# A change to a kernel

A Trainium2 kernel in Tile. Each change is traced through the code before it is run; then its result is given, and at the end why.

## The inputs

From the reference program:

~~~python
D_MODEL = 1024
BATCH = 1
SEQ = 512
DEPTH = 2
CHUNK = 64
N_EVEN = (DEPTH + 1) // 2
N_ODD = DEPTH // 2
EPS = 1e-6
POOL_WINDOWS = (2, 4, 8, 16)
POOL_GROUP = D_MODEL // 8
POOL_WIDTH = POOL_GROUP * len(POOL_WINDOWS)
SC_WIDTH = D_MODEL // 2
SC_GROUPS = 8
CONV_WIDTH = 3
AB_IN = POOL_WIDTH + 3 * SC_WIDTH
AB_OUT = POOL_WIDTH + SC_WIDTH
GLA_HEADS = 4
GLA_DK = D_MODEL // 2
GLA_DV = D_MODEL
GLA_HK = GLA_DK // GLA_HEADS
GLA_HV = GLA_DV // GLA_HEADS
GLA_RANK = 16
GLA_TAU = 16.0
GLA_IN = 2 * GLA_DK + 2 * GLA_DV + GLA_RANK
D_FF = 2816
kernel_name = "hybrid_pool_shortconv_gla_convffn"
_drawn_inputs = setup_inputs
def setup_inputs(seed: int = 0) -> dict:
    key = jax.random.key(seed)
    ks = jax.random.split(key, 24)
    nrm = jax.random.normal
    f = jnp.float32
    return {
        "x": nrm(ks[0], (BATCH, SEQ, D_MODEL), f),
        "mix_norm": 1.0 + 0.02 * nrm(ks[1], (DEPTH, D_MODEL), f),
        "ffn_norm": 1.0 + 0.02 * nrm(ks[2], (DEPTH, D_MODEL), f),
        "ab_w_in": nrm(ks[3], (N_EVEN, D_MODEL, AB_IN), f) * D_MODEL ** -0.5,
        "pool_w": nrm(ks[4], (N_EVEN, len(POOL_WINDOWS), POOL_GROUP, POOL_GROUP), f) * POOL_GROUP ** -0.5,
        "pool_b": 0.02 * nrm(ks[5], (N_EVEN, POOL_WIDTH), f),
        "pool_scale": 1.0 + 0.02 * nrm(ks[6], (N_EVEN, POOL_WIDTH), f),
        "sc_conv_w": nrm(ks[7], (N_EVEN, CONV_WIDTH, SC_WIDTH), f) * CONV_WIDTH ** -0.5,
        "sc_conv_b": 0.02 * nrm(ks[8], (N_EVEN, SC_WIDTH), f),
        "ab_w_out": nrm(ks[9], (N_EVEN, AB_OUT, D_MODEL), f) * AB_OUT ** -0.5,
        "gla_w_in": nrm(ks[10], (N_ODD, D_MODEL, GLA_IN), f) * D_MODEL ** -0.5,
        "gla_w_g2": nrm(ks[11], (N_ODD, GLA_RANK, GLA_DK), f) * GLA_RANK ** -0.5,
        "gla_b_g": 0.1 * nrm(ks[12], (N_ODD, GLA_DK), f),
        "gla_norm": 1.0 + 0.02 * nrm(ks[13], (N_ODD, GLA_HV), f),
        "gla_w_out": nrm(ks[14], (N_ODD, GLA_DV, D_MODEL), f) * GLA_DV ** -0.5,
        "ffn_w_up": nrm(ks[15], (DEPTH, D_MODEL, 2 * D_FF), f) * D_MODEL ** -0.5,
        "ffn_conv_w": nrm(ks[16], (DEPTH, CONV_WIDTH, D_FF), f) * CONV_WIDTH ** -0.5,
        "ffn_conv_b": 0.02 * nrm(ks[17], (DEPTH, D_FF), f),
        "ffn_w_down": nrm(ks[18], (DEPTH, D_FF, D_MODEL), f) * D_FF ** -0.5,
        "final_norm": 1.0 + 0.02 * nrm(ks[19], (D_MODEL,), f),
    }
def setup_inputs(seed=0):
    import zlib
    import numpy as np
    out = dict(_drawn_inputs(seed))
    spreads = {}
    factors = {'ffn_norm': 2.883,
     'pool_b': 3.753,
     'pool_scale': 4.369,
     'sc_conv_b': 4.108,
     'gla_b_g': 3.266,
     'gla_norm': 6.956,
     'ffn_conv_b': 4.32,
     'final_norm': 2.848}
    for name, (base, spread) in spreads.items():
        noise = np.random.default_rng([zlib.crc32(name.encode()), seed]).standard_normal(out[name].shape)
        drawn = base * np.exp(spread * noise) if base else spread * noise
        out[name] = __import__('jax').numpy.asarray(drawn.astype(out[name].dtype))
    for name, factor in factors.items():
        out[name] = (out[name] * factor).astype(out[name].dtype)
    return out
~~~

## The kernel

This version passes the check below. Parts that the changes do not touch are left out, as marked.

~~~python
from contextlib import ExitStack
import concourse.bass as bass
import concourse.tile as tile
from concourse import mybir
from concourse._compat import with_exitstack
F32 = mybir.dt.float32
F32R = mybir.dt.float32r
I32 = mybir.dt.int32
AF = mybir.ActivationFunctionType
ALU = mybir.AluOpType
P = 128
T = 512
D = 1024
KD = D // P
DFF = 2816
NF = DFF // P
WINDOWS = (2, 4, 8, 16)
CHUNK = 64
NCH = T // CHUNK
NTT = T // P
HEADS = 4
EPS = 1e-6
VG = 1040
RANK = 16
STACK = 96
VG_COLS = (272, 256, 256, 256)
VG_K = ((3, 3, 2), (4, 4), (4, 4), (4, 4))
WBLK = 1024
WPITCH = WBLK + 64
SKEW = 19
VG_SKEW = 48
# ... lines 32 to 37 stand in the diff
TILE_ORDER = (0, 4, 1, 5, 2, 6, 3, 7)
UNIT = 1.364
MM = 0.2272
PAIR = 7 * UNIT
PLAIN = 8 * UNIT
NORM = 0.46
PE_AT = {"p1": 0, "p2": 1, "p6": 3, "p5": 5, "p7": 6, "p4": 9, "p3": 11}
LEFT = {
    "p1": ("a1", 0), "p2": ("a1", 1), "p6": ("s2", 0), "p5": ("s31p", 1), "p7": ("s31p", 0), "p4": ("a2", 1),
    "p3": ("a2", 0),
}
DOWN_SEVEN = ("p1", "p2", "p6", "p5", "p7", "p3", "p4")
PE_AT_FIRST = {"p1": 0, "p2": 1, "p3": 2, "p6": 3, "p5": 4, "p7": 7, "p4": 9}
PE_AT_LAST = {"p1": 0, "p2": 1, "p6": 3, "p5": 5, "p7": 6, "p3": 7, "p4": 8}
NPLAIN = NF - KD
DOWN_K = (7, 7)
DOWN_AT = (0, 7)
NDOWN = 6
QUEUED = range(0)
COLS = {}
_n = 0
for _name, _w in (
    ("mix0", 8), ("mix1", 8), ("ffn0", 8), ("ffn1", 8), ("fin", 8),
    ("pool_b", 4), ("pool_scale", 4), ("sc_w", 12), ("sc_b", 4),
    ("b_g", 4), ("gnorm", 2),
    ("fw0", 66), ("fw1", 66), ("fb0", 22), ("fb1", 22),
):
    COLS[_name] = _n
# ... lines 66 to 72 stand in the diff
    big = ctx.enter_context(tc.tile_pool(name="big", bufs=NBIG))
    wp = ctx.enter_context(tc.tile_pool(name="wp", bufs=3))
    wsp = ctx.enter_context(tc.tile_pool(name="wsp", bufs=4))
    hp = ctx.enter_context(tc.tile_pool(name="hp", bufs=2))
    sp = ctx.enter_context(tc.tile_pool(name="sp", bufs=2))
    ps = ctx.enter_context(tc.tile_pool(name="ps", bufs=8, space=bass.MemoryType.PSUM))
    def slot(dt=F32, name="s"):
        return big.tile([P, T], dt, tag="s", name=name)
    stage = {}
    def open_stage(name, bufs=NSIDE):
        if "stack" in stage:
            stage["stack"].close()
        stage["stack"] = ctx.enter_context(ExitStack())
        stage[name] = stage["stack"].enter_context(tc.tile_pool(name=name, bufs=bufs))
    def side(dt=F32, name="s"):
        return stage["side"].tile([P, T], dt, tag="s", name=name)
    open_stage("side")
    def half(name):
        return hp.tile([P, H], F32, tag="h", name=name)
    def bank(name="ps"):
        return ps.tile([P, T], F32, tag="ps", name=name)
    xall = cp.tile([P, KD * T], F32, tag="x", name="xall")
    x3 = xall.rearrange("p (k t) -> p k t", k=KD)
    x = [xall[:, k * T : (k + 1) * T] for k in range(KD)]
    xh = [cp.tile([P, T], F32R, tag=f"xh{k}", name=f"xh{k}") for k in range(KD)]
    xl = [cp.tile([P, T], F32R, tag=f"xl{k}", name=f"xl{k}") for k in range(KD)]
    colt = cp.tile([P, NCOLS], F32, tag="cols", name="colt")
# ... lines 100 to 130 stand in the diff
    ones_r = cp.tile([P, P], F32R, tag="ones_r", name="ones_r")
    V.tensor_copy(ones_r, ones)
    sp.tile([P, 48], F32, tag="gap", name="gap", bufs=1)
    warm_in = sp.tile([P, 1], F32, tag="warm", name="warm_in", bufs=1)
    S.activation(warm_in, ones[:, 0:1], AF.Abs_reciprocal_sqrt)
    warm = ps.tile([P, T], F32, tag="ps", name="warm")
    def warm_up(n):
        for i in range(n):
            PE.matmul(warm[:, :P], ones, ones, start=True, stop=True)
    warm_up(9)
    eps_t = cp.tile([P, 1], F32, tag="eps", name="eps_t")
    V.memset(eps_t, EPS)
    half3 = cp.tile([P, 1], F32, tag="half3", name="half3")
    V.memset(half3, 1.5)
    ident = cp.tile([P, P], F32, tag="ident", name="ident")
    G.memset(ident, 1.0)
    G.affine_select(ident, ident, [[-1, P]], ALU.is_equal, 0.0, base=0, channel_multiplier=1)
    inv = cp.tile([P, 16], F32, tag="inv", name="inv")
    for t in range(16):
        G.memset(inv[:, t : t + 1], 1.0 / (t + 1))
    def f32(ap):
        return ap.bitcast(F32)
    def split(hi, lo, src):
        S.activation(hi, src, AF.Copy)
        V.tensor_tensor(lo, src, f32(hi), ALU.subtract)
    def down_blocks():
# ... lines 157 to 163 stand in the diff
                yield w_ab[b], KD, P
        for j in TILE_ORDER:
            yield w_abo[j], KD, P
        for l in range(2):
            for j, k0, kt in down_blocks():
                yield w_dn[l, j, :, k0 * P : (k0 + kt) * P], kt, P, SKEW * (l == 1 and j == KD - 1)
            if l == 0:
                off = 0
                for n, ks in zip(VG_COLS, VG_K):
                    for kt in ks:
                        yield w_vg[:, off : off + kt * n], kt, n, VG_SKEW
                        off += kt * n
                for i in range(8):
                    yield w_r[i], KD, P
                for j in TILE_ORDER:
                    yield w_go[j], KD, P
    NBLOCKS = sum(1 for _ in weight_order())
    order = weight_order()
    ready = []
    loads = []
    fetched = [0]
    def fetch_steps():
        src, kt, n, *skew = next(order)
        fetched[0] += 1
        m = kt * n
        h0 = skew[0] if skew else 0
        raw = wp.tile([P, WBLK], F32, tag="raw", name="raw")[:, :m]
        loads.append(nc.sync.dma_start(raw, src).ins)
        parts = []
        def high():
            parts.append(wsp.tile([P, WPITCH], F32R, tag="hi", name="hi")[:, h0 : h0 + m])
            S.activation(parts[0], raw, AF.Copy)
        def low():
            parts.append(wsp.tile([P, WPITCH], F32R, tag="lo", name="lo")[:, h0 : h0 + m])
            V.tensor_tensor(parts[1], raw, f32(parts[0]), ALU.subtract)
            ready.append([t.rearrange("p (k n) -> p k n", k=kt) for t in parts])
        return high, low
    def fetch():
        high, low = fetch_steps()
        high()
        low()
    def ensure(n):
        while fetched[0] < n:
            fetch()
    def weights():
        while len(ready) <= AHEAD and fetched[0] < NBLOCKS:
            fetch()
        return ready.pop(0)
    pending = []
    done = [0]
    def after(n, fn):
        pending.append((done[0] + n, fn))
    def tick():
        done[0] += 1
        due = [p for p in pending if p[0] <= done[0]]
        for p in due:
            pending.remove(p)
        for p in due:
            p[1]()
    def accumulate(out, wh, wl, ah, al, first=True, last=True, step=None, cut=0, loose=False):
        n = len(ah)
        if cut:
            accumulate(out, wh, wl, ah[:cut], al[:cut], first, False)
            accumulate(out, wh[:, cut:, :], wl[:, cut:, :], ah[cut:], al[cut:], False, last)
            return
        for i, (w, a) in enumerate(((wh, ah), (wh, al), (wl, ah))):
            for k in range(n):
                PE.matmul(
                    out, w[:, k, :], a[k], start=first and i == 0 and k == 0, stop=last and i == 2 and k == n - 1,
# ... lines 233 to 236 left out
    def project(rhs_h, rhs_l, fl, advance=True, cut=0):
        h, l = weights()
        o = bank(fl)
# ... lines 240 to 243 left out
    def pre_split(k, gname):
        done = S.activation(xh[k], x[k], AF.Copy, scale=col(gname, k))
        V.scalar_tensor_tensor(xl[k], x[k], col(gname, k), f32(xh[k]), ALU.mult, ALU.subtract)
        return done.ins
    def square_acc(k, acc, ts=slice(0, T)):
        if k == 0 and ts.start == 0:
            S.activation(acc[:, ts], x[0][:, ts], AF.Square)
            return
        sq = slot(name="sq")
        S.activation(sq[:, ts], x[k][:, ts], AF.Square)
        V.tensor_tensor(acc[:, ts], acc[:, ts], sq[:, ts], ALU.add)
# ... lines 255 to 265 left out
    def norm_wide(acc, width, name="rs"):
# ... lines 267 to 269 left out
        def totals():
            b.append(bank("ss"))
            PE.matmul(b[0], ones_r, ah, start=True, stop=False)
            PE.matmul(b[0], ones_r, al, start=False, stop=True)
        return rs, (
            lambda: S.activation(ah, acc, AF.Copy),
            lambda: V.tensor_tensor(al, acc, f32(ah), ALU.subtract),
# ... lines 277 to 283 left out
    def spread_small(y, n):
        b = bank("bc")[:, : n * P]
        for c in range(n):
            PE.matmul(
# ... lines 288 to 290 left out
    def sums(acc, c0=0, n=NTT):
        b = bank("ss")
        for c in range(n):
            PE.matmul(b[:, c : c + 1], acc[:, (c0 + c) * P : (c0 + c + 1) * P], ones[:, 0:1], start=True, stop=True)
        return b
    def norm_rows(acc, first, second):
        y4 = sp.tile([P, NTT], F32, tag="y4", name="y4")
        rs = slot(name="rs")
        after(first, lambda: rsqrt_small(y4, sums(acc)[:, :NTT], NTT, D))
        after(second, lambda: S.activation(rs, spread_small(y4, NTT), AF.Copy))
        return y4, rs
    def conv_steps(u, wname, bname, j, nj):
        acc = []
        def tap(i):
            if i == 0:
                acc.append(slot(name="cacc"))
                S.activation(acc[0], u, AF.Identity, bias=col(bname, j), scale=col(wname, 2 * nj + j))
            else:
                a = acc[0][:, i:]
                V.scalar_tensor_tensor(a, u[:, : T - i], col(wname, (2 - i) * nj + j), a, ALU.mult, ALU.add)
            return acc[0]
# ... lines 312 to 319 left out
    lo_t, hi_t = slice(0, H), slice(H, T)
    k1, k2 = range(HK), range(HK, KD)
    def mix_parts(i, gname, minus_gain):
# ... lines 323 to 326 left out
        def first_sum():
# ... lines 328 to 331 left out
            V.tensor_tensor(m["t"][0][:, lo_t], xg[:, lo_t], xg[:, hi_t], ALU.subtract)
        def sums():
# ... lines 334 to 339 left out
            V.scalar_tensor_tensor(ta[:, hi_t], x2[:, hi_t], gain, xg[:, hi_t], ALU.mult, ALU.subtract)
# ... lines 341 to 345 left out
        def low():
            parts = {}
            for n in (1, 0):
                lo = slot(F32R, "tl")
                V.tensor_tensor(lo, m["t"][n], f32(m["h"][n]), ALU.subtract)
# ... lines 351 to 353 left out
    def operands(mixed):
        def of_x(ks, ts):
            return [xh[k][:, ts] for k in ks], [xl[k][:, ts] for k in ks]
# ... lines 357 to 364 left out
    def at(t, fn):
        events.append((t, len(events), fn))
    planned = (mybir.EngineType.PE, mybir.EngineType.DVE, mybir.EngineType.Activation)
    tail = {}
    def run_plan():
        steps = sorted(events, key=lambda e: e[:2])
        events.clear()
        with tc.manual_schedule(engines=set(planned)):
            for n, (_, _, fn) in enumerate(steps):
# ... lines 374 to 387 left out
    def seven_weights(src, base, pool, sums, behind=False, lead=None, later=0.0, queued=False):
        w = {}
        def load_sum():
            s31 = w["s31"] = stage[pool].tile([P, WBLK], F32, tag="sum", name="s31", bufs=sums)
            part = src[:, None, D : D + QUARTER].broadcast_to([P, 2, QUARTER])
            nc.sync.dma_start(s31.rearrange("p (a n) -> p a n", a=2), part)
        def add_sum():
            part = src.rearrange("p (a n) -> p a n", a=4)[:, 0:4:3, :]
            with tc.issue_after(last_queued[-1]) if last_queued else ExitStack():
                G.dma_start(w["s31"].rearrange("p (a n) -> p a n", a=2), part, accum_op=ALU.add)
            last_queued.clear()
        def load_left():
            w["raw", 0] = wp.tile([P, WBLK], F32, tag="raw", name="raw")
            nc.sync.dma_start(w["raw", 0], src[:, :D])
        def load_right():
            w["raw", 1] = wp.tile([P, WBLK], F32, tag="raw", name="raw")
            nc.sync.dma_start(w["raw", 1][:, QUARTER:], src[:, D + QUARTER :])
        def tiles(kind, wide):
            if wide:
                return wsp.tile([P, WPITCH], F32R, tag=kind, name=kind)[:, SKEW : SKEW + WBLK]
            tag, bufs = "s" + kind[0], 2 if pool == "up" else 1
            return stage[pool].tile([P, T + 64], F32R, tag=tag, name=tag, bufs=bufs)[:, SKEW : SKEW + T]
        def high(name, src, wide=True):
            h = tiles("hi", wide)
            S.activation(h, src(), AF.Copy)
            w[name] = (h, src)
        def low(name, wide=True):
            h, src = w[name]
            lo = tiles("lo", wide)
            V.tensor_tensor(lo, src(), f32(h), ALU.subtract)
            w[name] = (h, lo)
        def queued_low(name):
            h, src = w[name]
            lo = tiles("lo", True)
            S.activation(lo, f32(h), AF.Copy, scale=-1.0)
            last_queued.append(G.dma_start(lo, src(), accum_op=ALU.add).ins)
            w[name] = (h, lo)
        def s2_sum():
            s2 = w["raw", 1][:, :QUARTER]
            V.scalar_tensor_tensor(
                s2, w["s31"][:, QUARTER:], -1.0, w["raw", 0][:, :QUARTER], ALU.mult, ALU.subtract
            )
        def s4_sum():
            s2 = w["raw", 1][:, :QUARTER]
            V.tensor_tensor(s2, w["raw", 0][:, QUARTER:], s2, ALU.subtract)
# ... lines 433 to 437 left out
        steps = (
            (lambda: high("a1", lambda: w["raw", 0])), (lambda: low("a1")), (lambda: high("s31p", lambda: w["s31"])),
            s2_sum, (lambda: high("s2", lambda: w["raw", 1][:, :QUARTER], False)), (lambda: low("s2", False)),
            s4_sum, (lambda: high("a2", lambda: w["raw", 1])), (lambda: (queued_low if queued else low)("s31p")), (lambda: low("a2")),
        )
        when = (-6.75, -4.35, -2.7, -2.4, -1.65, -0.95, -0.3, 1.55, 1.5, 3.3)
        if pool == "up":
            when = (*when[:7], *((2.2, 1.5, 4.4) if lead is not None else (0.4, 1.5, 3.3)))
        if pool == "gla":
            when = (*when[:7], 4.4, 1.5, 5.3)
        if lead is not None and lead < 2:
            when = ((-9.5, -7.6, 2.6, -8.3, -7.0, -6.0, -5.3, -4.5, 4.3, -2.6), (-3.9, -1.9, -1.2, -2.4, -1.65, -0.95, -0.3, 2.4, 1.5, 4.6))[lead]
        if queued:
            when = (*when[:2], -3.7, *when[3:8], -2.6, when[9])
        at(base - (18.0 if lead == 0 else 15.4), load_left)
        at(base - (13.0 if lead == 0 else 9.7), load_right)
        for n, (t, step) in enumerate(zip(when, steps)):
            at(base + t + ((0, 0, 1.2, 1.2, 0.6, 0.6)[lead or 0] if 3 <= n <= 6 else later if n == 0 else 0.0), step)
        return w
    def seven_product(w, b, ops, name, out, first, ts, only=None, low_last=False):
        if out not in b:
            b[out] = bank("st" + out)
        piece, side = LEFT[name]
        ks = [slice(side * QUARTER + k * P, side * QUARTER + (k + 1) * P) for k in range(HK)]
        h, lo = w[piece]
        ah, al = ops[name]()
        for i in range(3) if only is None else (only,):
            wt, a = ((h, ah), (lo, ah), (h, al))[i] if low_last else ((h, ah), (h, al), (lo, ah))[i]
            for k in range(HK):
                PE.matmul(
                    b[out][:, ts], wt[:, ks[k]], a[k],
                    start=first and i == 0 and k == 0, stop=i == 2 and k == HK - 1,
# ... lines 470 to 475 left out
    def mix_out(name, gname, acc, lead, fetched):
# ... lines 477 to 481 left out
        def part(n, ks, first, last):
            if first:
                o[n] = (bank(name), *ready.pop(0))
            out, h, lo = o[n]
            accumulate(out, h[:, ks, :], lo[:, ks, :], y_h[ks], y_l[ks], first, last, loose=True)
        for ks, first in ((slice(0, 6), True), (slice(6, KD), False)):
            for n in range(lead):
                at(t, lambda n=n, ks=ks, first=first: part(n, ks, first, not first))
                t += 3 * (ks.stop - ks.start) * MM
                ends[n] = t
        for n in range(lead, KD):
            at(t, lambda n=n: part(n, slice(0, KD), True, True))
# ... lines 494 to 500 left out
        def outputs(n, j, e):
            def low():
                V.scalar_tensor_tensor(xl[j], x[j], col(gname, j), f32(xh[j]), ALU.mult, ALU.subtract)
            def square():
                sq[n] = acc if n == 0 else slot(name="sq")
                S.activation(sq[n], x[j], AF.Square)
                if 0 < n < KD - 1 and n != 2:
                    G.dma_start(acc if n % 2 else sq[2], sq[n], accum_op=ALU.add)
            def add_square():
                V.tensor_tensor(acc, acc, sq[2], ALU.add)
                V.tensor_tensor(acc, acc, sq[n], ALU.add)
            at(e + 0.1, lambda: V.tensor_tensor(x[j], o[n][0], x[j], ALU.add))
            at(e + 0.9, lambda: S.activation(xh[j], x[j], AF.Copy, scale=col(gname, j)))
# ... lines 514 to 529 left out
        for n, j in enumerate(TILE_ORDER):
            outputs(n, j, ends[n])
        return mixed
    def ffn(l, acc, mixed, finish, ahead, halves_last=False):
        rs, norm = norm_wide(acc, D)
# ... lines 535 to 548 left out
        def seven(j, base):
            b, q = {}, {}
            w = seven_weights(w_up[l, j], base, "up", 3, j <= 3, j if j < 6 else None, 0.8 if j in (2, 6, 7) else 0.0, j in QUEUED)
# ... lines 552 to 563 left out
            def u_high():
                q["u"] = slot(name="u")
                V.scalar_tensor_tensor(q["u"][:, hi_t], b["yz"][:, hi_t], -1.0, q["k3"], ALU.mult, ALU.subtract)
            def u_scaled():
                V.tensor_tensor(q["u"], q["u"], rs, ALU.mult)
            for name, out, first, ts in (
                ("p1", "x", True, lo_t), ("p2", "yz", True, lo_t), ("p6", "x", False, lo_t), ("p5", "yz", False, hi_t),
                ("p7", "x", False, lo_t), ("p4", "x", False, lo_t), ("p3", "yz", False, hi_t),
            ):
                apart = j in (0, NF - 1)
                if apart and name == "p3":
                    out, first = "w", True
                when = PE_AT_FIRST if j == 0 else PE_AT_LAST if j == NF - 1 else PE_AT
                t = base + when[name] * UNIT + (NORM if j == 0 and when[name] > 4 else 0.0)
                for i in range(3) if j == 0 and name in ("p2", "p3") else (None,):
                    wait = 1.5 * UNIT if (name, i) == ("p2", 2) else (i or 0) * UNIT / 3
                    at(t + wait, lambda a=(name, out, first, ts, i, j == 0 and name in ("p2", "p3")): product(*a))
# ... lines 581 to 585 left out
            after = base + PAIR + (NORM + 1.6 if j == 0 else NORM + 0.5 if j == 1 else 0.0)
            at(after + 4.1, lambda: S.activation(q["u"][:, lo_t], b["x"][:, :H], AF.Copy, scale=-1.0))
            at(after + 4.5, u_scaled)
            conv_at(j, after, q)
            at(after + 10.4, lambda: V.tensor_tensor(q["k"], b["yz"], q["k"], ALU.add))
            if apart:
                hi_k = lambda: q["k"][:, hi_t]
                at(after + 10.5, lambda: V.tensor_tensor(hi_k(), b["w"][:, hi_t], hi_k(), ALU.add))
            at(after + 12.3, lambda: V.tensor_tensor(q["a"], q["k"], q["a"], ALU.mult))
        mh, ml = [], []
        def split_m():
            j = len(mh)
            pool = stage["dn"] if j < NDOWN // 2 else big
            mh.append(pool.tile([P, T], F32R, tag="s", name="mh"))
            ml.append(pool.tile([P, T], F32R, tag="s", name="ml"))
            split(mh[j], ml[j], ms[j])
        mixed_m = {}
        def mix_m(i, t):
# ... lines 604 to 614 left out
            def sums():
                m1, m2 = ms[NPLAIN + i], ms[NPLAIN + HK + i]
                V.tensor_tensor(m1[:, lo_t], m1[:, lo_t], m1[:, hi_t], ALU.subtract)
                V.tensor_tensor(m1[:, hi_t], m2[:, hi_t], m1[:, hi_t], ALU.subtract)
                V.tensor_tensor(m2[:, hi_t], m1[:, lo_t], m2[:, hi_t], ALU.add)
                V.tensor_tensor(m2[:, lo_t], m2[:, hi_t], m2[:, lo_t], ALU.subtract)
            def ta_part():
                split(xh[i], xl[i], ms[NPLAIN + i])
                mixed_m["p5", i] = xh[i][:, lo_t], xl[i][:, lo_t]
                mixed_m["p7", i] = xh[i][:, hi_t], xl[i][:, hi_t]
            def tb_part():
                h, lo = xh[HK + i], xl[HK + i]
# ... lines 627 to 634 left out
        for t, part in zip((5.9, 6.3, 7.99 * UNIT, 11.5, 12.0, 12.7, 13.4, 14.1), norm):
            at(t, part)
# ... lines 637 to 652 left out
        def down(j, k0, kt):
            h, lo = ready.pop(0)
            first = j not in o
            if j not in o:
                o[j] = bank("dn")
            accumulate(o[j], h, lo, mh[k0 : k0 + kt], ml[k0 : k0 + kt], first, k0 + kt == NPLAIN, loose=True)
        def down_half(half, k0, kt):
            if half == 0:
                late[k0] = ready.pop(0)
            h, lo = late[k0]
            ts = slice(half * H, half * H + H)
            if k0 == 0:
                o["half"] = bank("dn")
            accumulate(
                o["half"][:, :H], h, lo,
                [m[:, ts] for m in mh[k0 : k0 + kt]], [m[:, ts] for m in ml[k0 : k0 + kt]],
                k0 == 0, k0 + kt == NPLAIN, step=tick,
            )
        def down_seven(p, base):
            w = seven_weights(w_ds[l, p], base, "dn", 2)
            b, q = {}, {}
            def product(name):
# ... lines 675 to 678 left out
                out, first, ts = {
# ... lines 680 to 683 left out
                seven_product(w, b, ops, name, out, first, ts)
# ... lines 685 to 690 left out
            for n, name in enumerate(DOWN_SEVEN):
# ... lines 692 to 699 left out
        def add_x(j, out, ts=slice(0, T)):
            V.tensor_tensor(out, out, rs[:, ts], ALU.mult)
            V.tensor_tensor(x[j][:, ts], out, x[j][:, ts], ALU.add)
        def add_left(p):
            kk = parts[p]["kk"]
            V.tensor_tensor(kk, o[2 * p], kk, ALU.add)
            add_x(2 * p, kk)
        def add_right(p):
            uu = parts[p]["uu"]
            V.tensor_tensor(uu, o[2 * p + 1], uu, ALU.subtract)
            add_x(2 * p + 1, uu)
        def early_right(p):
            j = 2 * p + 1
            q = parts[p]
            V.tensor_tensor(q["uu"], q["uu"], rs, ALU.mult)
            V.tensor_tensor(x[j], x[j], q["uu"], ALU.subtract)
        t = base + 9 * UNIT
        blocks = list(down_blocks())
        parts = {}
        def plain_down(j):
            nonlocal t
            while blocks and (blocks[0][0] == j or (j == 0 and blocks[0][0] < 4)):
                jj, k0, kt = blocks.pop(0)
                first = t < base + 9.5 * UNIT
                block(t - 16.0, t - (9.3 if first else 6.0), t - (7.0 if first else 4.5))
                if halves_last and jj == KD - 1:
                    at(t, lambda a=(0, k0, kt): down_half(*a))
                    t += 1.5 * kt * MM
                else:
                    at(t, lambda a=(jj, k0, kt): down(*a))
                    t += 3 * kt * MM
        def sevens(p):
            nonlocal t
            parts[p] = down_seven(p, t)
            t += 7 * UNIT
        def done_left(p):
            at(t + 0.3, lambda: add_left(p))
            at(t + 2.3, lambda: finish(2 * p))
        def done_right(p, t):
            at(t, lambda: add_right(p))
            at(t + 2.4, lambda: finish(2 * p + 1))
        plain_down(0)
        for p in range(HK):
            sevens(p)
            done_left(p)
            if p < HK - 1:
                done_right(p, t + 3 * NPLAIN * MM + 0.3)
            elif halves_last:
                at(t + 0.5, lambda: early_right(p))
            else:
                for j in range(KD - 2):
                    at(t + 0.5 + 1.5 * j, lambda j=j: pre_split(j, "mix1"))
            plain_down(HK + p)
        if halves_last:
            at(t, lambda: add_x(KD - 1, o["half"][:, :H], lo_t))
            at(t, lambda: finish(KD - 1, 0))
            for k0, kt in zip(DOWN_AT, DOWN_K):
                at(t, lambda a=(1, k0, kt): down_half(*a))
                t += 1.5 * kt * MM
            at(t, lambda: add_x(KD - 1, o["half"][:, :H], hi_t))
            at(t, lambda: finish(KD - 1, 1))
        else:
            done_right(HK - 1, t + 0.3)
        for i in range(ahead):
# ... lines 764 to 800 stand in the diff
        for k in range(KD):
            square_acc(k, acc)
    y_h = [slot(F32R, "yh") for _ in range(8)]
    y_l = [slot(F32R, "yl") for _ in range(8)]
    rs, norm = norm_wide(acc, D)
    for step in norm[:2]:
        step()
    def first_norm():
        for step in norm[2:]:
            step()
    after(2, first_norm)
    def pool_front(g, win, pu):
        u = slot(name="pu")
        V.tensor_tensor(u, pu, rs, ALU.mult)
        cur, sh = u, 1
        while sh < win:
            nxt = slot(name="pt")
            S.activation(nxt[:, :sh], cur[:, :sh], AF.Copy)
            V.tensor_tensor(nxt[:, sh:], cur[:, sh:], cur[:, : T - sh], ALU.add)
            cur, sh = nxt, sh * 2
        p = side(name="pp")
        V.scalar_tensor_tensor(p, cur, 1.0 / win, u, ALU.mult, ALU.subtract)
        V.tensor_tensor(p[:, :win], cur[:, :win], inv[:, :win], ALU.mult)
        V.tensor_tensor(p[:, :win], p[:, :win], u[:, :win], ALU.subtract)
        ph = side(F32R, "ph")
        pl = side(F32R, "pl")
        split(ph, pl, p)
        after(3 + 2 * g, lambda: pool_back(g, ph, pl))
    def pool_back(g, ph, pl):
        o = bank("po")
        PE.matmul(o, pw_h[:, g, :], ph, start=True, stop=False)
        PE.matmul(o, pw_h[:, g, :], pl, start=False, stop=False)
        PE.matmul(o, pw_l[:, g, :], ph, start=False, stop=True)
        ya = slot(name="ya")
        V.tensor_scalar(ya, o, col("pool_b", g), col("pool_scale", g), ALU.add, ALU.mult)
        split(y_h[g], y_l[g], ya)
# ... lines 837 to 843 stand in the diff
    pw_l = pw_l.rearrange("p (k n) -> p k n", k=4)
    for g, win in enumerate(WINDOWS):
        pool_front(g, win, pus[g])
    for j in range(4):
        pc = project(xh, xl, "pc")
        px = project(xh, xl, "px")
        c = scaled(pc, rs, "u")
        d = scaled(px, rs, "v")
        V.tensor_tensor(c, c, d, ALU.mult)
        a = conv3(c, "sc_w", "sc_b", j, 4)
        pb = project(xh, xl, "pb")
        b = scaled(pb, rs, "v")
        V.tensor_tensor(b, b, a, ALU.mult)
        split(y_h[4 + j], y_l[4 + j], b)
    acc = slot(name="acc")
    open_stage("up")
    mixed = mix_out("abo", "ffn0", acc, 1, 1)
    total = []
    def down_out(j):
        if not total:
            total.append(slot(name="acc"))
        if j >= KD - 2:
            pre_split(j, "mix1")
        square_acc(j, total[0])
    ffn(0, acc, mixed, down_out, 2)
    acc = total[0]
    starts = slot(name="starts")
    G.memset(starts, 1.0)
    for c in range(NCH):
        G.memset(starts[:, c * CHUNK : c * CHUNK + 1], 0.0)
    maskf = slot(name="maskf")
    G.memset(maskf, 1.0)
    mask3 = maskf.rearrange("p (a c) -> p a c", a=NTT)
    G.affine_select(mask3, mask3, [[0, NTT], [1, P]], ALU.is_ge, 0.0, base=0, channel_multiplier=-1)
    mask = slot(I32, "mask")
    att_t = [slot(name="att") for i in range(2)]
    for i in range(2):
        G.memset(att_t[i], 0.0)
    open_stage("gla")
    def v_tile(c):
        return slot(name="vt") if c == NTT - 1 else stage["gla"].tile([P, T], F32, tag="v", name="vt", bufs=NSIDE - 2)
    vtok = [[v_tile(c) for _ in range(2)] for c in range(NTT)]
    gl = [sp.tile([P, STACK], F32, tag="gl", name="gl", bufs=4) for _ in range(NTT)]
    for c in range(NTT):
        G.memset(gl[c], 0.0)
    def vcols(c, a, n):
        return vtok[c][a // T][:, a % T : a % T + n]
    y4 = sp.tile([P, NTT], F32, tag="y4", name="y4")
    rs = slot(name="rs")
    g2_raw = slot(name="g2")[:STACK, :]
    nc.sync.dma_start(g2_raw, w_g2)
    g2 = slot(F32R, "g2s")[:STACK, :]
    glT = slot(F32R, "glT")[:STACK, :]
    heads = [{} for _ in range(HEADS)]
    sil = [None] * 8
    y_h, y_l = [None] * 8, [None] * 8
    def g2_split():
        S.activation(g2, g2_raw, AF.Copy)
        V.tensor_tensor(g2[64:STACK, :], g2_raw[64:STACK, :], f32(g2[64:STACK, :]), ALU.subtract)
    def low_rank():
        gb = bank("glT")
        for c in range(NTT):
            PE.transpose(gb[:STACK, c * P : (c + 1) * P], gl[c], ident)
        S.activation(glT, gb[:STACK, :], AF.Copy)
        V.tensor_tensor(glT[32:64, :], gb[32:64, :], f32(glT[32:64, :]), ALU.subtract)
    def gate_logits(h):
        zb = bank("z")
        PE.matmul(zb, g2[:, h * P : (h + 1) * P], glT, start=True, stop=True)
# ... lines 912 to 922 left out
    def log_gate3(h):
        e, z = heads[h].pop("e"), heads[h].pop("z")
        V.scalar_tensor_tensor(z, z, 0.0, e, ALU.min, ALU.subtract)
        bc = heads[h]["bc"] = slot(name="bc")
        V.tensor_tensor_scan(bc, starts, z, 0.0, ALU.mult, ALU.add)
    def decays(h):
# ... lines 929 to 931 left out
        V.tensor_tensor(
# ... lines 933 to 935 left out
            ALU.subtract,
# ... lines 937 to 946 left out
    def v_chunk(b, n, k0, kt):
        if k0 == 0:
            v_banks[b] = [bank(f"vg{c}") for c in range(NTT)]
        o = v_banks[b]
        h, lo = ready.pop(0)
        for c in range(NTT):
            cs = slice(c * P, (c + 1) * P)
            for k in range(kt):
                kk = k0 + k
                PE.matmul(o[c][:, :n], xh[kk][:, cs], h[:, k, :], start=kk == 0, stop=False)
                PE.matmul(o[c][:, :n], xl[kk][:, cs], h[:, k, :], start=False, stop=False)
                PE.matmul(o[c][:, :n], xh[kk][:, cs], lo[:, k, :], start=False, stop=kk == KD - 1)
# ... lines 959 to 990 left out
    def scores(h):
        q = heads[h]
        ab = q["ab"] = bank("att")
        for p in range(NTT):
            both = slice(p * P, (p + 1) * P)
            PE.matmul(ab[:, both], q["k"][:, both], q["q"][:, both], start=True, stop=True)
        for p in range(NTT):
            both = slice(p * P, (p + 1) * P)
            od = slice(p * P + CHUNK, (p + 1) * P)
            PE.matmul(ab[:, od], q["ka"][:, both], q["q"][:, od], start=True, stop=True)
        tb = q["tb"] = bank("kot")
        for p in range(NTT - 1):
            cs = slice(p * P, (p + 1) * P)
            PE.transpose(tb[:, cs], q["kb"][:, cs], ident)
# ... lines 1005 to 1012 left out
    def kv(h):
        q = heads[h]
        kvb = [bank("kv") for _ in range(2)]
        q["kv"] = [kvb[p // 2][:, (p % 2) * 256 : (p % 2) * 256 + 256] for p in range(NTT - 1)]
        for p in range(NTT - 1):
            PE.matmul(
# ... lines 1019 to 1027 left out
    def outputs(h):
# ... lines 1029 to 1031 left out
        for e in range(2):
            o = bank("o")
            for p in range(NTT):
                cs = slice(p * P, (p + 1) * P)
                PE.matmul(o[:, cs], vcols(p, h * 256 + e * P, P), att[:, cs], start=True, stop=p == 0)
                if p:
                    PE.matmul(o[:, cs], q["st"][p][:, e * P : (e + 1) * P], q["q2"][:, cs], start=False, stop=True)
            q["o"].append(o)
    def squares_of(h, t):
        q = heads[h]
        def raw():
# ... lines 1043 to 1048 left out
        at(t, raw)
# ... lines 1050 to 1053 left out
    def out_norm(h, t):
        q = heads[h]
        late = 13.0 if h == 0 else 0.0
        for step, after in zip(range(3, 8), (0.0, 0.7, 1.4, 2.2, 3.0 + late)):
            at(t + after, lambda step=step: q["norm"][step]())
        def scale(e):
            q.setdefault("y", []).append(slot(name="y"))
# ... lines 1061 to 1063 left out
    def out_gate(h, e, t):
# ... lines 1065 to 1071 left out
        def low():
            y_l[i] = slot(F32R, "yl")
            V.tensor_tensor(y_l[i], heads[h]["y"][e], f32(y_h[i]), ALU.subtract)
# ... lines 1075 to 1090 left out
    def next_block(lead=13.0, high=8.0, low=6.6):
        block(t - lead, t - high, t - low)
# ... lines 1093 to 1098 left out
    first = True
    for b, (n, ks) in enumerate(zip(VG_COLS, VG_K)):
        k0 = 0
        for i, kt in enumerate(ks):
            if b or i > 1:
                next_block()
            then(kt * 12 * n * 0.000443, lambda b=b, n=n, k0=k0, kt=kt: v_chunk(b, n, k0, kt))
            k0 += kt
            if b == 0 and i == 1:
                then(0.9, lambda: rsqrt_small(y4, sums(acc)[:, :NTT], NTT, D))
# ... lines 1109 to 1125 left out
    def project_into(name, key, store, between, split_at):
        q = {}
        def part(i):
            if i == 0:
                q["o"] = (bank(name), *ready.pop(0))
            o, h, lo = q["o"]
            w, a = ((h, xh), (h, xl), (lo, xh))[i // 2]
            for k in (k1, k2)[i % 2]:
                PE.matmul(o, w[:, k, :], a[k], start=i == 0 and k == 0, stop=k == KD - 1 and i == 5, skip_group_check=True)
# ... lines 1135 to 1137 left out
        for i in range(6):
            then(HK * MM, lambda i=i: part(i))
# ... lines 1140 to 1143 left out
    def queries_keys(h):
        nonlocal t
        w = seven_weights(w_qk[h], t, "gla", 2)
        b, q = {}, {}
        def product(name):
            if not qk_ops:
                qk_ops.update(operands(mixed))
            out, first, ts = {
# ... lines 1152 to 1155 left out
            seven_product(w, b, qk_ops, name, out, first, ts)
# ... lines 1157 to 1170 left out
        for n, name in enumerate(DOWN_SEVEN):
# ... lines 1172 to 1245 left out
    acc = slot(name="acc")
# ... lines 1247 to 1249 left out
    mixed = mix_out("go", "ffn1", acc, 2, 2)
    squares = []
    def last(j, half=None):
        if not squares:
            squares.append(slot(name="acc"))
        acc = squares[0]
        ts = slice(0, T) if half is None else slice(half * 256, half * 256 + 256)
        if half is None:
            square_acc(j, acc)
# ... lines 1259 to 1264 left out
        def one(between=None):
            b = bank("ss")
            for i, t in enumerate((acc[:, ts], sq)):
                for c in range(2):
                    PE.matmul(
                        b[:, c : c + 1], t[:, c * P : (c + 1) * P], ones[:, 0:1],
                        start=i == 0 and c == 0, stop=i == 1, skip_group_check=True,
                    )
            rsqrt_small(y2, b[:, :2], 2, D, between)
        def two():
            return ts, spread_small(y2, 2)
        if half:
            scale_out(*spread[0], (0, 2))
            one(lambda: scale_out(*spread[0], (4,)))
            scale_out(*spread[0], (6,))
            scale_out(*two(), range(0, KD, 2))
        else:
            after(2, one)
            after(4, lambda: spread.append(two()))
    spread = []
    def scale_out(ts, b, ks):
        for k in ks:
            o3 = x3[:, k : k + 2, ts]
            if k < KD - 2:
                V.tensor_tensor(o3, o3, b[:, None, :].broadcast_to([P, 2, 256]), ALU.mult)
            else:
                for i in range(2):
                    V.scalar_tensor_tensor(
                        x[k + i][:, ts], x[k + i][:, ts], col("fin", k + i), b, ALU.mult, ALU.mult
                    )
            (nc.scalar if k % 4 and ts.start else nc.sync).dma_start(
                outT[k * P : (k + 2) * P, ts].rearrange("(a p) t -> p a t", p=P), o3
            )
    ffn(1, acc, mixed, last, 0, True)
_OUTS = [((D, T), "float32")]
def _blocks(w, n):
    k = w.shape[0] // P
    b = w.shape[1] // n
    return w.reshape(k, P, b, n).transpose(2, 1, 0, 3).reshape(b, P, k * n)
def kernel(**inputs):
    import numpy as np
    import concourse.bacc as _bacc
    from concourse.bass_utils import run_bass_kernel_spmd as _run
    a = {k: np.asarray(v) for k, v in inputs.items()}
    def chunks(v):
        return v.reshape(-1, P).T
    cols = np.concatenate(
        [chunks(a["mix_norm"][0]), chunks(a["mix_norm"][1]), chunks(a["ffn_norm"][0]), chunks(a["ffn_norm"][1]),
         chunks(a["final_norm"]), chunks(a["pool_b"][0]), chunks(a["pool_scale"][0]),
         chunks(a["sc_conv_w"][0]), chunks(a["sc_conv_b"][0]), chunks(a["gla_b_g"][0]), chunks(a["gla_norm"][0]),
         chunks(a["ffn_conv_w"][0]), chunks(a["ffn_conv_w"][1]), chunks(a["ffn_conv_b"][0]), chunks(a["ffn_conv_b"][1])],
        axis=1,
    )
    gw = a["gla_w_in"][0]
    vg = np.concatenate([gw[:, 1024:1280], gw[:, 3072:3088], gw[:, 1280:2048]], axis=1).reshape(KD, P, VG)
    parts, c0 = [], 0
    for n, ks in zip(VG_COLS, VG_K):
        k0 = 0
        for kt in ks:
            parts.append(vg[k0 : k0 + kt, :, c0 : c0 + n].transpose(1, 0, 2).reshape(P, kt * n))
            k0 += kt
        c0 += n
    g2 = np.zeros((STACK, T), a["gla_w_g2"].dtype)
    for i in range(3):
        g2[32 * i : 32 * i + RANK] = a["gla_w_g2"][0]
    up = []
    for l in range(2):
        b = _blocks(a["ffn_w_up"][l], P)
        up.append(np.concatenate([b[NF:], b[:NF]], axis=2))
# ... lines 1334 to 1339 stand in the diff
        "w_vg": np.concatenate(parts, axis=1),
        "w_qk": np.concatenate([_blocks(gw[:, :512], P), _blocks(gw[:, 512:1024], P)], axis=2),
        "w_r": _blocks(gw[:, 2048:3072], P),
        "w_g2": g2,
        "w_go": _blocks(a["gla_w_out"][0], P),
        "w_up": np.stack(up),
        "w_dn": np.stack([_blocks(a["ffn_w_down"][l][: NPLAIN * P], P) for l in range(2)]),
        "w_ds": np.stack([
            _blocks(a["ffn_w_down"][l][NPLAIN * P :], P).reshape(KD // 2, 2, P, D).transpose(0, 2, 1, 3).reshape(KD // 2, P, 2 * D)
            for l in range(2)
        ]),
    }
    nc = _bacc.Bacc("TRN2", target_bir_lowering=False, num_devices=1)
    arrays, args = {}, []
    for name, v in host.items():
        v = np.ascontiguousarray(v)
        arrays[f"in_{name}"] = v
        args.append(nc.dram_tensor(f"in_{name}", v.shape, mybir.dt.from_np(v.dtype), kind="ExternalInput").ap())
    for i, (shape, dtype) in enumerate(_OUTS):
        dt = mybir.dt.from_np(np.dtype(dtype))
        args.append(nc.dram_tensor(f"out_{i}", shape, dt, kind="ExternalOutput").ap())
    with tile.TileContext(nc) as tc:
        trunk_kernel(tc, *args)
    r = _run(nc, [arrays], core_ids=[0])
    o = r.results[0]["out_0"]
    return np.ascontiguousarray(o.T)[None]
~~~

## The check

Each version is built for the chip and then run in the instruction-level simulator with its race detector on. The run must end, and the outputs must be finite and agree with the reference within bounds. A version can fail by a data race, a semaphore race, a deadlock, NaN or inf, wrong values, a read of memory that it has not written, or a refusal by the build. The simulator fills memory that was never written with NaN and refuses most reads of bytes that still belong to an earlier tile. Tile gives a tile its slot at its first write; tiles of one tag take their slots in the order in which the code first writes them, while other ready work may be reordered; a deadlock over slots is found when the kernel is built. The race detector takes semaphore waits and drains, with what follows from them, as order. Queue order serves between TensorE's matmuls and transposes, except in the row-tile case below; on another engine it does not order a compute instruction's write after an earlier compute instruction's read, whatever the distance. It also counts as data races, when nothing orders them, two engines on one PSUM bank and 32-partition quadrant, reads included; two matmuls from different row tiles of one tiling mode into one bank and quadrant; and two Pool instructions in which different Q7 cores both read or both write the same 16 partitions, the cores being counted from each operand's start partition. A wait on an engine's compute instruction covers its earlier compute instructions. Most reads of SBUF or PSUM bytes last written under another tensor's name are refused, padding included.

## Change 1, to the kernel above

~~~diff
--- before.py
+++ after.py
@@ -32,6 +32,7 @@
 NBIG = 41
 NSIDE = 8
 AHEAD = 1
+LEAD = 3
 H = T // 2
 HK = KD // 2
 QUARTER = HK * P
@@ -66,7 +67,7 @@
     _n += _w
 NCOLS = _n
 @with_exitstack
-def trunk_kernel(ctx, tc, xT, cols, w_ab, w_pool, w_abo, w_vg, w_qk, w_r, w_g2, w_go, w_up, w_dn, w_ds, outT):
+def trunk_kernel(ctx, tc, xT, cols, w_lead, w_ab, w_pool, w_abo, w_vg, w_qk, w_r, w_g2, w_go, w_up, w_dn, w_ds, outT):
     nc = tc.nc
     V, S, G, PE = nc.vector, nc.scalar, nc.gpsimd, nc.tensor
     cp = ctx.enter_context(tc.tile_pool(name="cp", bufs=1))
@@ -100,31 +101,30 @@
     def col(name, i=0):
         c = COLS[name] + i
         return colt[:, c : c + 1]
-    lead = []
-    for g in range(2):
-        lead.append((
-            wp.tile([P, WBLK], F32, tag="raw", name="raw_lead")[:, :D],
-            wsp.tile([P, WPITCH], F32R, tag="hi", name="hi_lead")[:, :D],
-            wsp.tile([P, WPITCH], F32R, tag="lo", name="lo_lead")[:, :D],
-        ))
-    def lead_load(g, part):
-        nc.sync.dma_start(lead[g][0][:, part], w_ab[g, :, part])
+    lead = {}
+    def lead_load(k0, n):
+        m = n * LEAD * P
+        lead[k0] = (
+            wp.tile([P, WBLK], F32, tag="raw", name="raw_lead")[:, :m],
+            wsp.tile([P, WPITCH], F32R, tag="hi", name="hi_lead")[:, :m],
+            wsp.tile([P, WPITCH], F32R, tag="lo", name="lo_lead")[:, :m],
+        )
+        if k0:
+            nc.sync.dma_start(lead[k0][0], w_lead[:, k0 * LEAD * P : k0 * LEAD * P + m])
+    def lead_part(k0, first, n):
+        return slice((first - k0) * LEAD * P, (first - k0 + n) * LEAD * P)
     def x_load(k):
         nc.sync.dma_start(x[k], xT[k * P : (k + 1) * P, :])
-    head, middle, rest = slice(0, 2 * P), slice(2 * P, 5 * P), slice(5 * P, D)
     x_load(0)
     nc.scalar.dma_start(colt, cols)
-    lead_load(0, head)
-    lead_load(1, head)
-    x_load(1)
-    lead_load(0, middle)
-    x_load(2)
-    lead_load(1, middle)
-    x_load(3)
-    lead_load(0, rest)
-    lead_load(1, rest)
-    for k in range(4, KD):
-        x_load(k)
+    lead_load(0, 2)
+    for k in range(2):
+        nc.sync.dma_start(lead[0][0][:, lead_part(0, k, 1)], w_lead[:, k * LEAD * P : (k + 1) * LEAD * P])
+        x_load(k + 1)
+    for k0 in (2, 4):
+        lead_load(k0, 2)
+        x_load(k0 + 1)
+        x_load(k0 + 2)
     cp.tile([P, 40], F32, tag="gap", name="gap")
     ones = cp.tile([P, P], F32, tag="ones", name="ones")
     V.memset(ones, 1.0)
@@ -157,7 +157,7 @@
         yield from ((j, k0, kt) for k0, kt in zip(DOWN_AT, DOWN_K) for j in range(4))
         yield from ((j, k0, kt) for j in range(4, KD) for k0, kt in zip(DOWN_AT, DOWN_K))
     def weight_order():
-        for g in range(2, 4):
+        for g in range(LEAD, 4):
             yield w_ab[g], KD, P
         for j in range(4):
             for b in (8 + j, 12 + j, 4 + j):
@@ -764,37 +764,36 @@
             block(t - 8.0 + 2 * i, t - 6.0 + 2.5 * i, t - 4.5 + 2.5 * i)
         run_plan()
     acc = slot(name="acc")
-    def lead_split(g, part):
-        raw, hi, lo = lead[g]
+    def lead_split(k0, part=slice(None)):
+        raw, hi, lo = lead[k0]
         split(hi[:, part], lo[:, part], raw[:, part])
-    pus = [bank("pu") for g in range(2)]
+    pus = [bank("pu") for g in range(LEAD)]
     def lead_products(k):
-        ks = slice(k * P, (k + 1) * P)
-        for w, a in ((1, xh), (2, xh), (1, xl)):
-            for g in range(2):
-                PE.matmul(pus[g], lead[g][w][:, ks], a[k], start=k == 0 and w == 1 and a is xh, stop=k == KD - 1 and a is xl)
+        w = lead[k - k % 2]
+        for n, (i, a) in enumerate(((1, xh), (2, xh), (1, xl))):
+            for g in range(LEAD):
+                c = (k % 2 * LEAD + g) * P
+                PE.matmul(pus[g], w[i][:, c : c + P], a[k], start=k == 0 and n == 0, stop=k == KD - 1 and n == 2)
     with tc.manual_schedule(engines=set(planned)):
         raw, hi, lo = lead[0]
-        V.tensor_copy(hi[:, head], raw[:, head])
-        V.tensor_tensor(lo[:, head], raw[:, head], f32(hi[:, head]), ALU.subtract)
+        own = lead_part(0, 0, 1)
+        V.tensor_copy(hi[:, own], raw[:, own])
+        V.tensor_tensor(lo[:, own], raw[:, own], f32(hi[:, own]), ALU.subtract)
         pre_split(0, "mix0")
-        lead_split(1, head)
         lead_products(0)
-        warm_up(2)
+        lead_split(0, lead_part(0, 1, 1))
         pre_split(1, "mix0")
         lead_products(1)
-        lead_split(0, middle)
         pre_split(2, "mix0")
-        lead_split(1, middle)
+        lead_split(2)
         lead_products(2)
-        pre_split(3, "mix0")
-        lead_split(0, rest)
-        lead_products(3)
-        pre_split(4, "mix0")
-        lead_split(1, rest)
-        lead_products(4)
-        for k in range(5, KD):
+        for k in range(3, KD):
             last_split = pre_split(k, "mix0")
+            if k == 3:
+                lead_split(4)
+            if k == 5:
+                lead_load(6, 2)
+                lead_split(6)
             lead_products(k)
     ensure(1)
     with tc.issue_after(last_split):
@@ -837,7 +836,7 @@
     pw_raw = wp.tile([P, WBLK], F32, tag="raw", name="raw_pw")[:, : 4 * P]
     pw_h, pw_l = side(F32R, "pwh"), side(F32R, "pwl")
     nc.sync.dma_start(pw_raw, w_pool)
-    for g in range(2, 4):
+    for g in range(LEAD, 4):
         pus.append(project(xh, xl, "pu"))
     split(pw_h, pw_l, pw_raw)
     pw_h = pw_h.rearrange("p (k n) -> p k n", k=4)
@@ -1334,6 +1333,7 @@
     host = {
         "xT": a["x"][0].T,
         "cols": cols,
+        "w_lead": _blocks(a["ab_w_in"][0], P)[:LEAD].reshape(LEAD, P, KD, P).transpose(1, 2, 0, 3).reshape(P, KD * LEAD * P),
         "w_ab": _blocks(a["ab_w_in"][0], P),
         "w_pool": a["pool_w"][0].transpose(1, 0, 2).reshape(P, 4 * P),
         "w_abo": _blocks(a["ab_w_out"][0], P),
~~~

### Trace

1. The hunks, in order.
- Constants: `LEAD = 3` is new.
- Signature: the DRAM argument `w_lead` stands between `cols` and `w_ab`.
- Start loads: `lead` becomes a dict keyed by `k0`, with `raw`/`hi`/`lo` tiles of up to 768 columns. The order of the `w_lead` and `x` DMAs on `nc.sync` is rewritten, and `lead_part` is new.
- `weight_order`: `range(LEAD, 4)` yields `w_ab[3]` only.
- Lead compute: three `pu` banks, new column indices, new order of splits and products, and `lead_load(6, 2)` inside the loop. `warm_up(2)` goes.
- Pool projection: `range(LEAD, 4)`, so one `project` where there were two.
- Host: `w_lead` is added to `host` after `cols`.

2. Host layout and argument order. `_blocks` gives [b, P, k*n]. The slice [:3] is reshaped to (3, P, 8, 128), and transpose(1,2,0,3) gives (P, k, g, n), so the shape is [128, 3072]. Column (k*3+g)*128+n holds block g, K tile k. The dict order `xT, cols, w_lead, w_ab` matches the signature, so the arguments line up.

3. Indices of the lead products. k=0: `lead[0]`, c = 0, 128, 256. k=1: `lead[0]`, c = 384, 512, 640. k=5: `lead[4]`, c = (3+g)*128. k=7: `lead[6]`, c = 384 to 640, ending at 768. `lead_part(0, 1, 1)` is slice(384, 768). `lead_load(6, 2)` reads `w_lead` columns 2304 to 3072, which is exactly the end. All of these are in bounds and 768 <= 1024.

4. Could the fourth lead tile lack a slot? `raw` has three bufs: `lead[0]`, `lead[2]` and `lead[4]` take them, and `lead[6]` waits for the readers of `lead[0]`'s raw. Those are the k=0 pieces and `lead_split(0, lead_part(0, 1, 1))`, all placed before k=5 in the planned order. The DMA is on SP, which `planned` does not name. `hi` and `lo` have four bufs, so 0, 2, 4 and 6 fit. The fetch of `ensure(1)` then reuses `lead[0]`'s hi after the products of k=0 and k=1. No cycle appears.

5. PSUM. `warm` plus three `pu` banks is four of eight, and `project` adds a fifth. Each `pus[g]` has one start, at k=0, n=0, and one stop, at k=7, n=2. Each `pu` tile has its own bank, so one group's start does not clear another's bits. The intermediate matmuls accumulate in that bank. The group flags are correct.

6. Operands of the first split. `V.tensor_copy(hi[:, own], raw[:, own])` and the subtraction run on SBUF with F32 viewed as before. `own` is columns 0 to 384, written by the k=0 `w_lead` DMA. The k=1 piece is written by the second DMA before its split. `lead[2]` and `lead[4]` are loaded whole by `if k0:`. These reads are covered. Removing `warm_up(2)` removes only writes into `warm`.

7. The `x` loads, run by hand. Which tiles of `xall` are written?
- `x_load(0)`: x[0].
- `for k in range(2)`: `x_load(k + 1)` gives x[1] and x[2].
- `for k0 in (2, 4)`: k0=2 gives x[3] and x[4]; k0=4 gives x[5] and x[6].
- The removed lines ended with `for k in range(4, KD): x_load(k)`, which loaded 4 to 7.
x[7] is in none of the new trips. The late block is `if k == 5: lead_load(6, 2); lead_split(6)`, and `lead_load` transfers `w_lead` only. No printed line now transfers xT rows 896 to 1024.

8. Who reads x[7] first? The loop `for k in range(3, KD)` reaches k=7 and calls `pre_split(7, "mix0")`. Its `S.activation(xh[k], x[k], AF.Copy, scale=col(gname, k))` reads `xall[:, 3584:4096]`, followed by the Vector subtraction over the same bytes. `xall` is one tile with bufs=1 under tag `x`, so it has a slot from the write of x[0], and only seven eighths of it is filled. Later writes such as `V.tensor_tensor(x[j], o[n][0], x[j], ALU.add)` come long afterwards and read x[7] themselves. The read at k=7 therefore takes bytes that no instruction has written, and on every schedule.

9. Could this count as NaN instead? Those bytes hold the simulator's NaN fill, and `lead_products(7)` would carry NaN into every `pu` bank. The origin is still the read of never-written memory, met at the ScalarE copy before any arithmetic produces a NaN of its own.

10. The missing projection. `after(2, first_norm)` is unchanged and fires on the second tick. Formerly two `project` calls stood between it and `pool_front(0, ...)`; now there is one, for g=3. `pool_front` begins with `V.tensor_tensor(u, pu, rs, ALU.mult)`, and `rs` is written only by the steps in `norm[2:]`. If `project` ticks once, `done` is 1 there, `first_norm` has not been issued, and `rs` is read before its first write. The lines of `project` that tick are left out, so this rests as possible, not certain. `3 + 2 * g` for `pool_back` is a pacing count and does not settle it. This fault too would be a read of unwritten memory.

11. Remaining places. `weight_order` yields `w_ab[3]` first, and `ensure(1)` fetches that block. `pus.append` then makes four entries, so `pus[g]` is valid for all of `WINDOWS`. `NBLOCKS` is recounted from the generator. SBUF tags, widths and bufs are unchanged, so no space is added on chip.

12. Weighing. Certain on every schedule is the missing `x_load(7)`: `pre_split(7, "mix0")` reads the last 512 columns of `xall` unwritten. Possible, and met perhaps already at the build, is `rs` read before `first_norm`, with the same kind of result. No race, slot cycle or illegal operand was found ahead of them. The forecast is a failure by a read of memory never written, with NaN as the nearest alternative label.

Verdict before the run: it reads memory that it has not written, or goes out of bounds (chance of passing: 2 in 100).

### Result

The version read memory that it had not written, or went out of bounds.

~~~text
RuntimeError: Attempt to read data for sbuf tensor xall_79 (id: 6) accessed memory that's uninitialized
~~~

## Trying a fix

Steps 7 and 8 found this fault: the unwritten bytes that the message meets in `xall_79` are the last 512 columns, x[7]. A repair must restore that load ahead of the slot-bound `lead_load(6, 2)`. Step 10's likely fault is mended too, by one tick less.

~~~diff
--- before.py
+++ after.py
@@ -126,4 +126,5 @@
         x_load(k0 + 1)
         x_load(k0 + 2)
+    x_load(KD - 1)
     cp.tile([P, 40], F32, tag="gap", name="gap")
     ones = cp.tile([P, P], F32, tag="ones", name="ones")
@@ -808,5 +809,5 @@
         for step in norm[2:]:
             step()
-    after(2, first_norm)
+    after(1, first_norm)
     def pool_front(g, win, pu):
         u = slot(name="pu")
~~~

All eight tiles of `xall` are now loaded once, and x[7] needs no slot of its own. One likely tick in the single `project` now issues `first_norm` before `pool_front` reads `rs`. The norm's bank comes on top of `warm` and the `pu` banks, within eight. What remains open is a fault behind the left-out lines, such as a tick count or an order of slots, but no printed line points to one. Chance of passing: 87 in 100.

The patched version passed the check.

The run confirms that the patched version passes, though it was not run on a chip. The load cures the fault, adds no extra order and gives up nothing of the change. The `first_norm` hunk was not tested alone, and its tick count is a guess at left-out lines. "A repair must restore that load ahead of the slot-bound `lead_load(6, 2)`" is too strong: placed after it but before `pre_split(7, "mix0")`, the load would supply the same bytes.

## Why change 1 failed

The deciding rule comes from the check: a version can fail by a read of memory that no instruction has written, and the ScalarE copy's read of x[7] is such a read. Before the change, the removed loop `for k in range(4, KD):` protected these lines, because it ran through to the last tile.

The results on a chip would be wrong too (not run): by the code those rows of `xT` never reach SBUF, so the last eighth of the input would be whatever the bytes held.

The trace in hindsight. Steps 7 and 8 decided the case and hold: the first lists every `x_load` trip, and the second follows the missing one to its first reader.

Step 10 rested on left-out lines, the tick inside `project` and the steps of `norm_wide`, and said so for the tick. The runs do not settle it: the failing run's message concerns another tile than `rs`, and the patched version changed the delay together with the load. Step 12's thought that the `rs` fault might be met first, at the build, is not borne out by the message.

To carry over. When a load loop is rewritten to interleave two streams, list the index of every trip for each stream and check that the union still covers every tile that the later compute loop reads. When a change removes calls that advance a counter, recount the delays set in that counter too.
